# A change to a kernel

A Trainium2 kernel in Tile for eight cores. Each change is traced through the code before it is run; then its result is given, and at the end why.

## The inputs

From the reference program:

~~~python
D_MODEL = 1024
BATCH = 1
SEQ = 256
DEPTH = 1
SB_HEAD_DIM = 64
SB_WIDTH = D_MODEL
SB_HEADS = SB_WIDTH // SB_HEAD_DIM
QUERY_BLOCK = 128
ML_HEADS = 4
ML_WIDTH = D_MODEL
ML_HEAD_DIM = ML_WIDTH // ML_HEADS
ML_CHUNK = 64
CONV_WIDTH = 4
N_EXPERTS = 32
TOP_K = 4
D_FF = D_MODEL
SWIGLU_LIMIT = 7.0
SWIGLU_ALPHA = 1.702
MOE_BLOCK = 128
N_MOD = 6
EPS = 1e-6
IN_SPLIT = (SB_WIDTH, SB_WIDTH, SB_WIDTH, 2 * ML_WIDTH, ML_WIDTH, ML_WIDTH, ML_HEADS, ML_HEADS, D_MODEL, D_MODEL)
N_IN = 3 * SB_WIDTH + 4 * ML_WIDTH + 2 * ML_HEADS + 2 * D_MODEL
kernel_name = "hybrid_stickbreak_mlstm_moe_adaln"
_drawn_inputs = setup_float32
def setup_float32(seed: int = 0) -> dict:
    key = jax.random.key(0)
    ks = jax.random.split(key, 24)
    f32 = jnp.float32
    nrm = lambda k, shape, s: jax.random.normal(k, shape, f32) * s
    return {
        "x": nrm(ks[0], (BATCH, SEQ, D_MODEL), 1.0),
        "c": nrm(ks[1], (BATCH, D_MODEL), 1.0),
        "ada_w": nrm(ks[2], (DEPTH, D_MODEL, N_MOD * D_MODEL), 0.2 * D_MODEL ** -0.5),
        "ada_b": nrm(ks[3], (DEPTH, N_MOD * D_MODEL), 0.02),
        "norm1_g": 1.0 + nrm(ks[4], (DEPTH, D_MODEL), 0.02),
        "w_in": nrm(ks[5], (DEPTH, D_MODEL, N_IN), D_MODEL ** -0.5),
        "conv_w": nrm(ks[6], (DEPTH, CONV_WIDTH, 2 * ML_WIDTH), CONV_WIDTH ** -0.5),
        "conv_b": nrm(ks[7], (DEPTH, 2 * ML_WIDTH), 0.02),
        "ml_b_i": nrm(ks[8], (DEPTH, ML_HEADS), 0.1),
        "ml_b_f": jnp.broadcast_to(jnp.linspace(3.0, 6.0, ML_HEADS, dtype=f32), (DEPTH, ML_HEADS))
                   + nrm(ks[9], (DEPTH, ML_HEADS), 0.1),
        "ml_norm_g": 1.0 + nrm(ks[10], (DEPTH, ML_WIDTH), 0.02),
        "w_branch_a": nrm(ks[11], (DEPTH, SB_WIDTH, D_MODEL), SB_WIDTH ** -0.5),
        "w_branch_b": nrm(ks[12], (DEPTH, ML_WIDTH, D_MODEL), ML_WIDTH ** -0.5),
        "w_out": nrm(ks[13], (DEPTH, D_MODEL, D_MODEL), D_MODEL ** -0.5),
        "norm2_g": 1.0 + nrm(ks[14], (DEPTH, D_MODEL), 0.02),
        "router_w": nrm(ks[15], (DEPTH, D_MODEL, N_EXPERTS), D_MODEL ** -0.5),
        "router_b": nrm(ks[16], (DEPTH, N_EXPERTS), 0.01),
        "expert_w1": nrm(ks[17], (DEPTH, N_EXPERTS, D_MODEL, 2 * D_FF), D_MODEL ** -0.5),
        "expert_b1": nrm(ks[18], (DEPTH, N_EXPERTS, 2 * D_FF), 0.01),
        "expert_w2": nrm(ks[19], (DEPTH, N_EXPERTS, D_FF, D_MODEL), D_FF ** -0.5),
        "expert_b2": nrm(ks[20], (DEPTH, N_EXPERTS, D_MODEL), 0.01),
        "final_g": 1.0 + nrm(ks[21], (D_MODEL,), 0.02),
    }
def setup_float32(seed=0):
    import zlib
    import numpy as np
    out = dict(_drawn_inputs(seed))
    spreads = {}
    factors = {'ada_b': 3.565,
     'norm1_g': 8.0,
     'conv_w': 3.561,
     'conv_b': 200.0,
     'ml_b_i': 200.0,
     'ml_b_f': 3.798,
     'ml_norm_g': 8.0,
     'norm2_g': 8.0,
     'router_b': 8.0,
     'expert_b1': 31.096,
     'expert_b2': 64.0,
     'final_g': 20.906}
    for name, (base, spread) in spreads.items():
        noise = np.random.default_rng([zlib.crc32(name.encode()), seed]).standard_normal(out[name].shape)
        drawn = base * np.exp(spread * noise) if base else spread * noise
        out[name] = jnp.asarray(drawn.astype(out[name].dtype))
    for name, factor in factors.items():
        out[name] = (out[name] * factor).astype(out[name].dtype)
    return out
def setup_inputs():
    return {k: jnp.asarray(v).astype(jnp.bfloat16) for k, v in setup_float32(0).items()}
~~~

## The kernel

This version passes the check below. Parts that the changes do not touch are left out, as marked.

~~~python
from concourse import mybir
import concourse.bass as bass
BF = mybir.dt.bfloat16
F = mybir.dt.float32
ALU = mybir.AluOpType
ACTF = mybir.ActivationFunctionType
G8 = [list(range(8))]
EPS = 1e-6
CAP = 64
DEPTH = 4
NRING = 14
def input_shard_spec():
    ax = ("core_a", "core_b", "hbm")
    return {
        "ada_w": (None, None, ax),
        "expert_w1": (None, ax, None, None),
        "expert_w2": (None, ax, None, None),
        "expert_b1": (None, ax, None),
        "expert_b2": (None, ax, None),
        "w_out": (None, ("core_a", "core_b"), None),
        "ml_norm_g": (None, ("core_a", "core_b")),
    }
def kernel(tc, ins, outs):
    nc = tc.nc
    V, A, P, T, S = nc.vector, nc.scalar, nc.gpsimd, nc.tensor, nc.sync
# ... lines 26 to 29 left out
    hv, pidv = hd, pid
# ... lines 31 to 34 left out
    with sbp as sb, ringp as ring, wkp as wk, psp as ps:
        nps = [0]
        def bank(name, dt=F, n=512, parts=128):
            return ps.tile([parts, n], dt, name=name, tag="bank")
        def t(name, shape, dt=F, tag=None):
            return sb.tile(shape, dt, name=name, tag=tag or name)
        def slot(name, shape, dt=BF):
            return ring.tile(shape, dt, name=name, tag="ring")
        x2v = ins["x"][0]
        rows = t("rows", [56, 128], BF)
        rows2 = t("rows2", [10, 128], BF)
        cwb = t("cwb", [10, 256], BF)
        c8 = t("c8", [8, 128], BF)
        xt = t("xt", [128, 2, 1024], BF, "s1")
        A.dma_start(out=xt[:], in_=x2v.rearrange("(b p) d -> p b d", p=128))
        S.dma_start(out=c8[:], in_=ins["c"][0, :].rearrange("(k p) -> k p", p=128))
# ... lines 51 to 55 left out
        S.dma_start(out=rows[0:48, :], in_=ins["ada_b"][0, :].rearrange("(k p) -> k p", p=128))
        S.dma_start(out=rows[48:56, :], in_=ins["norm1_g"][0, :].rearrange("(k p) -> k p", p=128))
        for j in range(2):
            S.dma_start(out=cwb[4 * j:4 * j + 4, :], in_=ins["conv_w"][0, :, bass.ds(hd * 256 + j * 1024, 256)])
        S.dma_start(out=cwb[8:10, :], in_=ins["conv_b"][0].rearrange("(j f) -> j f", j=2)[:, bass.ds(hd * 256, 256)])
        win = ins["w_in"][0].rearrange("(k p) f -> p k f", p=128)
        SYNC = mybir.DependencyInfo(mybir.DependencyClass.Sync, mybir.DependencyReason.DATA)
        dmas = []
        def big(dst, src):
            h = dst.shape[1] // 2
            for i in range(2):
                d = S.dma_start(out=dst[:, i * h:(i + 1) * h], in_=src[:, i * h:(i + 1) * h])
                if len(dmas) >= DEPTH:
                    tc.add_manual_dep(d.ins, dmas[-DEPTH].ins.name, SYNC, reason="throttle")
                dmas.append(d)
        WQ = slot("WQ", [128, 8, 512])
        WV = slot("WV", [128, 8, 512])
        WX = slot("WX", [128, 8, 512])
        WD = slot("WD", [128, 4096])
# ... lines 75 to 77 left out
        wx, wo = WX[:, :, 0:256], WX[:, :, 256:512]
        wout, wo2 = WD[:, 0:2048].rearrange("p (c f) -> p c f", c=2), WD[:, 2048:4096].rearrange("p (c f) -> p c f", c=2)
        def wload(dst, off):
            big(dst, win[:, :, bass.ds(off, 256)])
        u3 = hd * 256 + up * 3072
        wload(wq, u3)
        wload(wkk, u3 + 1024)
        wif = t("wif", [128, 8, 8], BF)
        S.dma_start(out=wif[:], in_=win[:, :, 7168:7176])
        wload(wv, u3 + 2048)
        wload(wg, hd * 256 + up * 1024 + 7176)
        big(wout, ins["w_out"][0].rearrange("(c p) f -> p c f", p=128))
        def memset(eng, name, shape, dt, val):
            z = t(name, shape, dt)
            eng.memset(z[:], val)
            return z
        def asel(out, in_, pattern, op, fill, base, cm):
            P.affine_select(out=out, in_=in_, pattern=pattern, compare_op=op, fill=fill, base=base, channel_multiplier=cm)
        onesb = memset(V, "onesb", [128, 128], BF, 1.0)
        onesf = memset(V, "onesf", [128, 256], F, 1.0)
        identb = t("identb", [128, 128], BF)
# ... lines 99 to 128 left out
        def load_w1(e, c):
            w = ring.tile([128, 8, 2, 256], BF, name=f"w1_{e}_{c}", tag="ring")
            for g in range(2):
                big(w[:, :, g, :], ins["expert_w1"][0, e].rearrange("(k p) (g c f) -> g c p k f", p=128, g=2, c=4)[g, c])
                if smalls:
                    smalls.pop(0)()
            w1c[e, c] = w
        def load_w2(e, c):
            if e == 3:
                w = ring.tile([128, 2, 8, 256], BF, name=f"w2_{e}_{c}", tag="ring")
                for g in range(2):
                    big(w[:, g], ins["expert_w2"][0, e].rearrange("(k p) (q f) -> q p k f", p=128, q=4)[2 * c + g])
            else:
                w = ring.tile([128, 4, 1024], BF, name=f"w2_{e}_{c}", tag="ring")
                for g in range(2):
                    big(w[:, 2 * g:2 * g + 2, :], ins["expert_w2"][0, e].rearrange("(c k p) f -> c p k f", p=128, c=4)[2 * c + g])
            w2c[e, c] = w
# ... lines 146 to 151 left out
        b2 = t("b2", [4, 1024], BF)
        def small0():
            S.dma_start(out=rw[:], in_=ins["router_w"][0].rearrange("(k p) e -> p k e", p=128))
            S.dma_start(out=rb[:], in_=ins["router_b"][0:1, :])
        def small1():
            for q in range(4):
                S.dma_start(out=xo[q * 32:(q + 1) * 32, :], in_=x2v[bass.ds(pid * 32, 32), q * 256:(q + 1) * 256])
        def small2():
            P.memset(b1[:], 0.0)
            S.dma_start(out=fgr[:], in_=ins["final_g"][:].rearrange("(q f) -> q f", q=4))
            S.dma_start(out=b1[0:4, :], in_=ins["expert_b1"][0])
            S.dma_start(out=b2[:], in_=ins["expert_b2"][0])
        def small3():
            S.dma_start(out=rows2[0:8, :], in_=ins["norm2_g"][0, :].rearrange("(k p) -> k p", p=128))
            S.dma_start(out=rows2[8:10, :], in_=ins["ml_norm_g"][0, :].rearrange("(k p) -> k p", p=128))
            S.dma_start(out=bif[0:1, :], in_=ins["ml_b_i"][0:1, :])
            S.dma_start(out=bif[32:33, :], in_=ins["ml_b_f"][0:1, :])
# ... lines 169 to 185 left out
        for b in range(2):
            sq = t(f"sq{b}", [128, 1024], BF, f"g{b}")
            if b:
                V.tensor_tensor_reduce(sq[:], xt[:, b, :], xt[:, b, :], 1.0, 0.0, ALU.mult, ALU.add, ssq[:, b:b + 1])
            else:
                A.activation(sq[:], xt[:, b, :], ACTF.Square, accum_out=ssq[:, b:b + 1])
        ms = t("ms", [128, 2])
        V.tensor_scalar(ms[:], ssq[:], 1.0 / 1024, EPS, op0=ALU.mult, op1=ALU.add)
        rst = t("rst", [128, 2])
        P.tensor_tensor(rst[:], ms[:], nhalf[:, 0:2], op=ALU.pow)
        dgh = t("dgh", [128, 2, 128], BF)
        dgl = t("dgl", [128, 2, 128], BF)
        for b in range(2):
            V.tensor_scalar(dgh[:, b], identf[:], rst[:, b:b + 1], None, op0=ALU.mult)
            V.scalar_tensor_tensor(dgl[:, b], identf[:], rst[:, b:b + 1], dgh[:, b], op0=ALU.mult, op1=ALU.subtract)
        xnp = []
        def mod_proj():
            mps = bank("mps")
            for j in range(6):
                for k in range(8):
                    T.matmul(mps[:, 2 * j:2 * j + 2], adaw[k // 4][:, k % 4, j * 128:(j + 1) * 128], chl[:, k, :], start=(k == 0), stop=(k == 7))
            mymod = t("mymod", [128, 6])
            V.tensor_reduce(mymod[:], mps[:, 0:12].rearrange("p (j h) -> p j h", h=2), axis=mybir.AxisListType.X, op=ALU.add)
            modg = t("modg", [128, 8, 6])
            return mymod, modg
        for k2 in range(4):
            if k2 == 2:
                mymod, modg = mod_proj()
            xp = bank(f"xp{k2}")
            n = 0
            for k in (2 * k2, 2 * k2 + 1):
                for b in range(2):
                    for dg in (dgh, dgl):
                        T.matmul(xp[:, (k % 2) * 256 + b * 128:(k % 2) * 256 + b * 128 + 128], xt[:, b, k * 128:(k + 1) * 128], dg[:, b], start=(n == 0), stop=(n == 7), skip_group_check=True)
                        n += 1
            xnp.append(xp)
        xn = [xnp[k // 2][:, (k % 2) * 256:(k % 2 + 1) * 256] for k in range(8)]
        with tc.collective(replica_groups=G8, shared_outs=[modg[:]], sems=1) as co:
            (r,) = co.sems
            inc = co.remote_dma_broadcast_einops(modg[:], mymod[:], remote_sem=r, repeat="R p f -> S p R f")
            co.wait_inc(r, inc, acquire=[modg[:]])
        cps2 = bank("cps2", BF, 1024)
        T.transpose(cps2[:, 0:56], rows[:], identb[0:56, 0:56])
        for c in range(2):
            T.transpose(cps2[:, 64 + 16 * c:74 + 16 * c], cwb[:, c * 128:(c + 1) * 128], identb[0:10, 0:10])
        cols = t("cols", [128, 56])
        V.tensor_copy(cols[:], cps2[:, 0:56])
        ccol = t("ccol", [128, 32])
        V.tensor_copy(ccol[:, 0:10], cps2[:, 64:74])
        V.tensor_copy(ccol[:, 16:26], cps2[:, 80:90])
        load_w1(0, 0)
        load_w1(0, 1)
        mod = t("mod", [128, 48])
        V.tensor_tensor(mod[:], modg[:].rearrange("p r f -> p (r f)"), cols[:, 0:48], op=ALU.add)
        A1 = t("A1", [128, 8])
        V.scalar_tensor_tensor(A1[:], mod[:, 8:16], 1.0, cols[:, 48:56], op0=ALU.add, op1=ALU.mult)
        hh = t("hh", [128, 8, 256], BF, "s3")
        hl = t("hl", [128, 8, 256], BF, "s2")
        for k in range(8):
            if k // 2 == 1:
                V.tensor_scalar(hh[:, k, :], xn[k], A1[:, k:k + 1], mod[:, k:k + 1], op0=ALU.mult, op1=ALU.add)
            else:
                A.activation(hh[:, k, :], xn[k], ACTF.Identity, scale=A1[:, k:k + 1], bias=mod[:, k:k + 1])
        wsel = memset(P, "wsel", [128, 8, 33], BF, 0.0)
        V.tensor_copy(wsel[:, :, 0:1], wif[:, :, bass.ds(hv, 1)])
        V.tensor_copy(wsel[:, :, 32:33], wif[:, :, bass.ds(hv + 4, 1)])
        def projT(dst, w, c, lo=False):
            n = 16 if lo else 8
            for i in range(n):
                k = i // 2 if lo else i
                hx = hl if (lo and i % 2) else hh
                T.matmul(dst, w[:, k, c * 128:(c + 1) * 128], hx[:, k, :], start=(i == 0), stop=(i == n - 1))
        def projV(dst):
            for b in range(2):
                for k in range(8):
                    T.matmul(dst[:, b * 256:(b + 1) * 256], hh[:, k, b * 128:(b + 1) * 128], wv[:, k, :], start=(k == 0), stop=(k == 7))
        yab = t("yab", [128, 2, 256], BF)
        vsb = t("vsb", [128, 2, 256], BF)
        def after(b_, a_):
            tc.add_manual_dep(b_.ins, a_.ins.name, mybir.DependencyInfo(mybir.DependencyClass.NoSync, mybir.DependencyReason.SCHED_ONLY), reason="order")
        onesw = memset(V, "onesw", [128, 512], BF, 0.0)
        def warm(n):
            wb = bank("wb")
            for i in range(n):
                T.matmul(wb[:], identb[:], onesw[:], start=True, stop=True)
        thg = t("thg", [128, 512], F)
        mrow = t("mrow", [8, 256])
        gps_ = {}
        def early_prep(part):
            if part == 0:
                gp = bank("gp")
                gps_[0] = gp
                for c in range(2):
                    projT(gp[:, c * 256:(c + 1) * 256], wg, c)
                mrp = bank("mrp")
                T.transpose(mrp[0:8, 0:128], mod[:, 16:24], identf[:])
                T.transpose(mrp[0:8, 128:256], mod[:, 40:48], identf[:])
                V.tensor_scalar(mrow[:, 0:128], mrp[0:8, 0:128], 0.5, None, op0=ALU.mult)
                V.tensor_copy(mrow[:, 128:256], mrp[0:8, 128:256])
                return
            for j in range(2):
                gb_ = bank("gb_")
                for k in range(4):
                    T.matmul(gb_[:, k * 128:(k + 1) * 128], selr[:, j * 4 + k, :], mrow[:, 0:128], start=True, stop=True)
                V.tensor_tensor(wo2[:, :, j * 512:(j + 1) * 512], wout[:, :, j * 512:(j + 1) * 512], gb_[:].unsqueeze(1).broadcast_to([128, 2, 512]), op=ALU.mult)
        def gate_tanh():
            A.activation(thg[:], gps_[0][:], ACTF.Tanh, scale=0.5)
        def attention():
            S.dma_start(out=wx, in_=ins["w_branch_a"][0, :, bass.ds(hd * 256, 256)].rearrange("(k p) f -> p k f", p=128))
            warm(6)
            qks = [bank(f"qk{c}") for c in range(2)]
            for k in range(8):
                for c in range(2):
                    for i, w in enumerate((wq, wkk)):
                        T.matmul(qks[c][:, i * 256:(i + 1) * 256], w[:, k, c * 128:(c + 1) * 128], hh[:, k, :], start=(k == 0 and i == 0), stop=False, skip_group_check=True)
            for k in range(8):
                h3 = wk.tile([128, 256], F, name="h3")
                V.scalar_tensor_tensor(h3[:], xn[k], A1[:, k:k + 1], hh[:, k, :], op0=ALU.mult, op1=ALU.subtract)
                if k % 2:
                    A.activation(hl[:, k, :], h3[:], ACTF.Identity, bias=mod[:, k:k + 1])
                else:
                    V.tensor_scalar(hl[:, k, :], h3[:], mod[:, k:k + 1], None, op0=ALU.add)
            pre = t("pre", [1, 2])
# ... lines 309 to 325 left out
            for c in range(2):
# ... lines 327 to 332 left out
                for hx in range(2):
                    z = z2[hx]
                    T.matmul(z[:, 0:128], identb[:], negm[:], start=False, stop=False, skip_group_check=True)
                    T.matmul(z[:, 256:384], identb[:], negm[:], start=False, stop=False, skip_group_check=True)
                    z4[c, hx] = z
            for c in range(2):
                if c:
                    early_prep(0)
                for hx in range(2):
                    z = z4[c, hx]
                    sph = t(f"sph{c}{hx}", [128, 384], BF, f"a{2 * c + hx}")
                    A.activation(sph[:], z[:, 0:384], ACTF.Softplus)
                    spz = t(f"spz{c}{hx}", [128, 384], F, f"g{2 * c + hx}")
                    last = A.activation(spz[:], z[:, 0:384], ACTF.Softplus)
                    spl = wk.tile([128, 384], BF, name="spl")
                    V.tensor_tensor(spl[:], spz[:], sph[:], op=ALU.subtract)
# ... lines 349 to 353 left out
            pre2 = t("pre2", [1, 2])
            ex0 = A.activation(pre2[:], onesf[0:1, 0:2], ACTF.Exp)
            after(ex0, last)
            for c, hx, z, yp in zs:
                aT = t(f"aT{c}{hx}", [128, 384], BF, f"g{2 * c + hx}")
                after(A.activation(aT[:], z[:, 0:384], ACTF.Exp), ex0)
                sl = slice(hx * 64, hx * 64 + 64)
                vs = slice(c * 128 + hx * 64, c * 128 + hx * 64 + 64)
                T.matmul(yp[sl, 0:256], vsb[:, 0, vs], aT[:, 0:256], start=True, stop=False, skip_group_check=True)
                T.matmul(yp[sl, 128:256], vsb[:, 1, vs], aT[:, 256:384], start=False, stop=True, skip_group_check=True)
                if hx:
                    V.tensor_copy(yab[:, c, :], yp[:, 0:256])
            gate_tanh()
        zs = []
        def mlstm():
            warm(6)
            wdiag = t("wdiag", [128, 2, 10, 128], BF, "s6")
            for c in range(2):
                for i in range(10):
                    V.tensor_scalar(wdiag[:, c, i, :], identb[:], ccol[:, 16 * c + i:16 * c + i + 1], None, op0=ALU.mult)
            S.dma_start(out=wo, in_=win[:, :, bass.ds(hd * 256 + 6144, 256)])
            S.dma_start(out=wx, in_=ins["w_branch_b"][0, :, bass.ds(hd * 256, 256)].rearrange("(k p) f -> p k f", p=128))
            ngh = t("ngh", [128, 2])
            cps4 = bank("cps4", BF, 1024)
            T.transpose(cps4[:, 0:10], rows2[:], identb[0:10, 0:10])
            V.tensor_scalar(ngh[:], cps4[:, 8:10], 0.5, None, op0=ALU.mult)
            gps = bank("gps")
            for k in range(8):
                T.matmul(gps[0:33, 0:256], wsel[:, k, :], hh[:, k, :], start=(k == 0), stop=(k == 7))
            cps_ = []
            for n_, w in enumerate((wq, wkk)):
                cp = bank(f"cp{n_}")
                for c in range(2):
                    projT(cp[:, c * 256:(c + 1) * 256], w, c)
                cps_.append(cp)
            vps = bank("vps2")
            projV(vps)
# ... lines 391 to 423 left out
            for n_, (w, c0) in enumerate(((wq, 0), (wkk, 8))):
# ... lines 425 to 432 left out
                for c in range(2):
# ... lines 434 to 436 left out
                    for tap in (2, 1, 0):
                        d = 3 - tap
                        T.matmul(o[:, d:256], wdiag[:, c, 4 * n_ + tap, :], cs[:, c, 0:256 - d], start=False, stop=(tap == 0 and c == 1), skip_group_check=True)
                th = t(f"th{n_}", [128, 512], F, f"g{3 if n_ else 0}")
                A.activation(th[:], cv[:], ACTF.Tanh, scale=0.5)
                V.scalar_tensor_tensor(dst[:].rearrange("p c t -> p (c t)"), th[:], 1.0, cv[:], op0=ALU.add, op1=ALU.mult)
                qks.append(dst)
            mq, mk = qks
            op_ = bank("op_")
            for c in range(2):
                projT(op_[:, c * 256:(c + 1) * 256], wo, c)
            tho = t("tho", [128, 512], F, "g0")
            A.activation(tho[:], op_[:], ACTF.Tanh, scale=0.5)
            sps = bank("sps")
            for c in range(2):
                T.matmul(sps[:, 0:256], mk[:, c, 0:128], mq[:, c, :], start=(c == 0), stop=False, skip_group_check=True)
            for c in range(2):
                T.matmul(sps[:, 256:384], mk[:, c, 128:256], mq[:, c, 128:256], start=False, stop=(c == 1), skip_group_check=True)
            ST = t("ST", [128, 384], BF, "zb0")
            V.scalar_tensor_tensor(ST[:], sps[:, 0:384], 1.0 / 64, Wd[:], op0=ALU.mult, op1=ALU.mult)
            num = bank("num")
            dps = bank("dps")
            for c in range(2):
                T.matmul(num[:, c * 256:c * 256 + 256], vsb[:, 0, c * 128:(c + 1) * 128], ST[:, 0:256], start=(c == 0), stop=False, skip_group_check=True)
                T.matmul(num[:, c * 256 + 128:c * 256 + 256], vsb[:, 1, c * 128:(c + 1) * 128], ST[:, 256:384], start=False, stop=(c == 1), skip_group_check=True)
            T.matmul(dps[:, 0:1], ST[:, 0:128], onesb[:, 0:1], start=True, stop=False, skip_group_check=True)
            T.matmul(dps[:, 1:2], ST[:, 128:256], onesb[:, 0:1], start=False, stop=False, skip_group_check=True)
            T.matmul(dps[:, 1:2], ST[:, 256:384], onesb[:, 0:1], start=False, stop=False, skip_group_check=True)
            nsq = t("nsq", [128, 512], BF, "zb1")
            A.activation(nsq[:], num[:], ACTF.Square)
            for b in range(2):
                for c in range(2):
                    T.matmul(dps[:, 2 + b:3 + b], nsq[:, c * 256 + b * 128:c * 256 + b * 128 + 128], onesq[:, 0:1], start=False, stop=(b == 1 and c == 1), skip_group_check=True)
            early_prep(0)
            dab = t("dab", [128, 2])
            A.activation(dab[:], dps[:, 0:2], ACTF.Abs)
            V.tensor_tensor(dab[:], dab[:], emt[:], op=ALU.max)
            dsq = t("dsq", [128, 2])
            V.scalar_tensor_tensor(dsq[:], dab[:], EPS, dab[:], op0=ALU.mult, op1=ALU.mult)
            V.tensor_tensor(dsq[:], dps[:, 2:4], dsq[:], op=ALU.add)
            rh = t("rh", [128, 2])
            P.tensor_tensor(rh[:], dsq[:], nhalf[:], op=ALU.pow)
            rhb = bank("rhb")
            for b in range(2):
                dg = wk.tile([128, 128], F, name="dg")
# ... lines 482 to 491 left out
        with tc.If(up < 1) as cmp:
            attention()
        with cmp.Else():
            mlstm()
        with tc.collective(replica_groups=G8, shared_outs=[yall[:]], sems=1) as co:
            (r,) = co.sems
            inc = co.remote_dma_broadcast_einops(yall[:], yab[:], remote_sem=r, repeat="R p c f -> S p R c f")
            co.wait_inc(r, inc, acquire=[yall[:]])
        cps3 = bank("cps3", BF, 1024)
        T.transpose(cps3[:, 0:10], rows2[:], identb[0:10, 0:10])
        col2 = t("col2", [128, 10])
        V.tensor_copy(col2[:], cps3[:, 0:10])
        early_prep(1)
        warm(6)
        ysel = t("ysel", [128, 4, 512], BF, "s2")
        yav = yall[:].rearrange("p (h u) c t -> p h u (c t)", u=2)
        for i in range(2):
            V.tensor_copy(ysel[:, 2 * i:2 * i + 2, :], yav[:, 2 * i:2 * i + 2, bass.ds(up, 1), :].rearrange("p h u t -> p (h u) t"))
        mp = bank("mp")
        for c in range(2):
# ... lines 512 to 529 left out
        def late_prep():
# ... lines 531 to 546 left out
            V.tensor_copy(rw3[:], rw[:])
            V.tensor_tensor(rwf[:], rw3[:], A2[:].unsqueeze(2).broadcast_to([128, 8, 32]), op=ALU.mult)
            V.tensor_copy(rwh[:, :, 0:32], rwf[:])
            V.tensor_tensor(rwh[:, :, 32:64], rwf[:], rwh[:, :, 0:32], op=ALU.subtract)
            rbf = t("rbf", [1, 32])
            rbps = bank("rbps")
            for k in range(8):
                T.matmul(rbps[0:1, 0:32], mod[:, 24 + k:25 + k], rw3[:, k, :], start=(k == 0), stop=(k == 7))
            V.tensor_tensor(rbf[:], rbps[0:1, 0:32], rb[:], op=ALU.add)
            T.matmul(rbps[0:32, 64:96], onesf[0:1, 0:32], rbf[:], start=True, stop=True, skip_group_check=True)
            rbb = t("rbb", [32, 32])
            V.tensor_copy(rbb[:], rbps[0:32, 64:96])
            return gq, g2f, A2, rwh, rbb
        ra = t("ra", [128, 8, 256], BF, "s4")
        with tc.collective(replica_groups=G8, shared_outs=[ra[:]], sems=1) as co:
            (r,) = co.sems
            inc = co.remote_dma_broadcast_einops(ra[:], ymix[:].rearrange("p q b f -> p (q b) f"), remote_sem=r, rearrange="R (S u) c f -> S (c u) R f", sizes=dict(c=8, u=16))
            co.wait_inc(r, inc, acquire=[ra[:]])
        gq, g2f, A2, rwh, rbb = late_prep()
        xr = bank("xr")
        for k in range(8):
            T.matmul(xr[:, 0:256], identb[:], ra[:, k, :], start=(k == 0), stop=(k == 7))
        x2 = t("x2", [128, 256])
        V.tensor_tensor(x2[:], xr[:, 0:256], xo[:], op=ALU.add)
        def rms_scale(xx, name, toks=False):
            sqs = t(name + "q", [128, 256], F, "d1")
            s1 = t(name + "s", [128, 1])
# ... lines 574 to 596 left out
        X2 = t("X2", [128, 8, 256], BF, "s2")
        Wall = t("Wall", [128, 2, 32])
        with tc.collective(replica_groups=G8, shared_outs=[X2[:], Wall[:]], sems=2) as co:
# ... lines 600 to 622 left out
            inc1 = co.remote_dma_broadcast_einops(Wall[:], Wt[:], remote_sem=r1, repeat="R (b u) e -> S (R u) b e", sizes=dict(b=2, u=16))
            co.wait_inc(r0, inc, acquire=[X2[:]])
            co.wait_inc(r1, inc1, acquire=[Wall[:]])
        Wo = t("Wo", [128, 2, 4])
        V.tensor_copy(Wo[:], Wall[:, :, bass.ds(pidv * 4, 4)])
# ... lines 628 to 633 left out
        pm = t("pm", [128, 2, 4])
        V.scalar_tensor_tensor(pm[:, 0], mk_[:, 0], -1000.0, pp[:, 0:4], op0=ALU.mult, op1=ALU.add)
        V.scalar_tensor_tensor(pm[:, 1], mk_[:, 1], -1000.0, pp[:, 0:4], op0=ALU.mult, op1=ALU.add)
        V.tensor_tensor(pm[:, 1], pm[:, 1], mk_[:, 0], op=ALU.add)
        Sm = t("Sm", [128, 2, 4, CAP], BF)
        for b in range(2):
            V.tensor_tensor(Sm[:, b], iot[:].unsqueeze(1).broadcast_to([128, 4, CAP]), pm[:, b].unsqueeze(2).broadcast_to([128, 4, CAP]), op=ALU.is_equal)
        hg = t("hg", [128, 8, 4 * CAP], BF, "s3")
        for k in range(8):
            g_ = bank("g_")
            for b in range(2):
                T.matmul(g_[:, 0:4 * CAP], X2[:, (k // 2) * 2 + b, (k % 2) * 128:(k % 2 + 1) * 128], Sm[:, b].rearrange("p e n -> p (e n)"), start=(b == 0), stop=(b == 1))
            if k % 2:
                A.activation(hg[:, k, :], g_[:, 0:4 * CAP], ACTF.Identity, scale=A2[:, k:k + 1], bias=mod[:, 24 + k:25 + k])
            else:
                V.tensor_scalar(hg[:, k, :], g_[:, 0:4 * CAP], A2[:, k:k + 1], mod[:, 24 + k:25 + k], op0=ALU.mult, op1=ALU.add)
        for e in range(4):
            for c in range(4):
                if (e, c) not in w1c:
                    load_w1(e, c)
            for c in range(2):
                load_w2(e, c)
        def prep_combine():
            Wh = t("Wh", [128, 2, 4])
            V.tensor_scalar(Wh[:], Wo[:], 0.5, None, op0=ALU.mult)
            SW = t("SW", [128, 2, 4, 2, CAP], BF, "g0")
            for b in range(2):
                for d in range(2):
                    V.tensor_tensor(SW[:, b, :, d, :], Sm[:, b], Wh[:, b].unsqueeze(2).broadcast_to([128, 4, CAP]), op=ALU.mult)
            SWT = t("SWT", [128, 2, 4, 128], BF, "g1")
            for b in range(2):
                sp2 = bank("sp2", BF, 1024)
                for e in range(4):
                    T.transpose(sp2[:, e * 128:(e + 1) * 128], SW[:, b, e].rearrange("p d n -> p (d n)"), identb[:])
                V.tensor_copy(SWT[:, b].rearrange("p e t -> p (e t)"), sp2[:, 0:512])
            wtp = bank("wtp")
            for b in range(2):
                T.transpose(wtp[0:4, b * 128:(b + 1) * 128], Wo[:, b, :], identf[:])
            WT4 = t("WT4", [4, 2, 128], BF)
            V.tensor_copy(WT4[:].rearrange("p b t -> p (b t)"), wtp[0:4, 0:256])
            acc = [[bank(f"acc{b}{j}") for j in range(2)] for b in range(2)]
            for b in range(2):
                for j in range(2):
                    T.matmul(acc[b][j][:], WT4[:, b, :], b2[:, j * 512:(j + 1) * 512], start=True, stop=False, skip_group_check=True)
            return SWT, acc
        for e in range(4):
            act = wk.tile([128, 8, CAP], BF, name="act")
            xe = hg[:, :, e * CAP:(e + 1) * CAP]
            for c in range(4):
                w = w1c[e, c]
                gl = bank("gl")
                for g in range(2):
                    for j in range(2):
                        dst = gl[:, (g * 2 + j) * CAP:(g * 2 + j + 1) * CAP]
                        for k in range(8):
                            T.matmul(dst, w[:, k, g, j * 128:(j + 1) * 128], xe[:, k, :], start=(k == 0), stop=False)
                        T.matmul(dst, b1[:, g * 1024 + c * 256 + j * 128:g * 1024 + c * 256 + (j + 1) * 128], e4[:, e, :], start=False, stop=True)
                n = 2 * CAP
                gt = wk.tile([128, n], F, name="gt")
                V.tensor_scalar(gt[:], gl[:, 0:n], 7.0, None, op0=ALU.min)
                tg = wk.tile([128, n], F, name="tg")
                A.activation(tg[:], gt[:], ACTF.Tanh, scale=0.851)
                lt = wk.tile([128, n], F, name="lt")
                V.tensor_scalar(lt[:], gl[:, n:2 * n], -7.0, 7.0, op0=ALU.max, op1=ALU.min)
                V.scalar_tensor_tensor(gt[:], tg[:], 1.0, gt[:], op0=ALU.add, op1=ALU.mult)
                V.scalar_tensor_tensor(act[:, 2 * c:2 * c + 2, :].rearrange("p c n -> p (c n)"), lt[:], 1.0, gt[:], op0=ALU.add, op1=ALU.mult)
            if e == 0:
                SWT, acc = prep_combine()
            if e == 3:
                break
            yt = bank("yt")
            for k in range(8):
                for j in range(2):
                    T.matmul(yt[j * 64:j * 64 + CAP, :], act[:, k, :], w2c[e, k // 4][:, k % 4, j * 512:(j + 1) * 512], start=(k == 0), stop=(k == 7), skip_group_check=True)
            ys = wk.tile([128, 512], BF, name="ys")
            for j in range(2):
                V.tensor_tensor(ys[j * 64:j * 64 + CAP, :], yt[j * 64:j * 64 + CAP, :], g2f[j * 64:j * 64 + CAP, j * 512:(j + 1) * 512], op=ALU.mult)
            for b in range(2):
                for j in range(2):
# ... lines 713 to 715 left out
        with tc.collective(replica_groups=G8, shared_outs=[ra2[:]], sems=4) as co:
            incs = []
            for q in range(4):
# ... lines 719 to 723 left out
                yz = wk.tile([128, 256], BF, name="yz")
# ... lines 725 to 733 left out
            for q in range(4):
                co.wait_inc(co.sems[q], incs[q], acquire=[ra2[q * 32:(q + 1) * 32]])
        x3 = bank("x3")
        T.matmul(x3[:, 0:256], identf[:], x2[:], start=True, stop=False)
# ... lines 738 to 740 left out
        sq3 = t("sq3", [128, 256], F, "d1")
        A.activation(sq3[:], x3[:, 0:256], ACTF.Square, accum_out=s3[:])
        sp3 = bank("sp3")
        T.matmul(sp3[:, 0:1], bones[:].rearrange("p a b -> p (a b)"), s3[:], start=True, stop=True)
        me3 = t("me3", [128, 1])
        V.tensor_scalar(me3[:], sp3[:, 0:1], EPS, None, op0=ALU.add)
        r3 = t("r3", [128, 1])
        P.tensor_tensor(r3[:], me3[:], nhalf[:, 0:1], op=ALU.pow)
        fo = t("fo", [128, 256], BF)
        V.scalar_tensor_tensor(fo[:], x3[:, 0:256], r3[:], gq[:], op0=ALU.mult, op1=ALU.mult)
        fall = t("fall", [128, 8, 256], BF, "s6")
        with tc.collective(replica_groups=G8, shared_outs=[fall[:]], sems=2) as co:
            incs = [co.remote_dma_broadcast_einops(fall[i * 64:(i + 1) * 64], fo[i * 64:(i + 1) * 64], remote_sem=co.sems[i], repeat="R p f -> S p R f") for i in range(2)]
            for i in range(2):
                co.wait_inc(co.sems[i], incs[i], acquire=[fall[i * 64:(i + 1) * 64]])
        for q in range(4):
            (A if q % 2 else S).dma_start(out=outs[0][0][:, q * 256:(q + 1) * 256].rearrange("(r t) f -> t r f", t=32), in_=fall[q * 32:(q + 1) * 32])
~~~

## The check

Each version is built for the chip and then run in the instruction-level simulator with its race detector on. The run must end, and the outputs must be finite and agree with the reference within bounds. A version can fail by a data race, a semaphore race, a deadlock, NaN or inf, wrong values, a read of memory that it has not written, or a refusal by the build. The simulator fills memory that was never written with NaN and refuses most reads of bytes that still belong to an earlier tile. Tile gives a tile its slot at its first write; tiles of one tag take their slots in the order in which the code first writes them, while other ready work may be reordered; a deadlock over slots is found when the kernel is built. The race detector takes semaphore waits and drains, with what follows from them, as order. Queue order serves between TensorE's matmuls and transposes, except in the row-tile case below; on another engine it does not order a compute instruction's write after an earlier compute instruction's read, whatever the distance. It also counts as data races, when nothing orders them, two engines on one PSUM bank and 32-partition quadrant, reads included; two matmuls from different row tiles of one tiling mode into one bank and quadrant; and two Pool instructions in which different Q7 cores both read or both write the same 16 partitions, the cores being counted from each operand's start partition. A wait on an engine's compute instruction covers its earlier compute instructions. Most reads of SBUF or PSUM bytes last written under another tensor's name are refused, padding included.

## Change 1, to the kernel above

~~~diff
--- before.py
+++ after.py
@@ -198,7 +198,6 @@
         for b in range(2):
             V.tensor_scalar(dgh[:, b], identf[:], rst[:, b:b + 1], None, op0=ALU.mult)
             V.scalar_tensor_tensor(dgl[:, b], identf[:], rst[:, b:b + 1], dgh[:, b], op0=ALU.mult, op1=ALU.subtract)
-        xnp = []
         def mod_proj():
             mps = bank("mps")
             for j in range(6):
@@ -208,47 +207,52 @@
             V.tensor_reduce(mymod[:], mps[:, 0:12].rearrange("p (j h) -> p j h", h=2), axis=mybir.AxisListType.X, op=ALU.add)
             modg = t("modg", [128, 8, 6])
             return mymod, modg
-        for k2 in range(4):
-            if k2 == 2:
-                mymod, modg = mod_proj()
-            xp = bank(f"xp{k2}")
+        mymod, modg = mod_proj()
+        xnp = [bank(f"xp{k2}") for k2 in range(2)]
+        def norm_x(k2):
+            xp = xnp[k2]
             n = 0
             for k in (2 * k2, 2 * k2 + 1):
                 for b in range(2):
                     for dg in (dgh, dgl):
                         T.matmul(xp[:, (k % 2) * 256 + b * 128:(k % 2) * 256 + b * 128 + 128], xt[:, b, k * 128:(k + 1) * 128], dg[:, b], start=(n == 0), stop=(n == 7), skip_group_check=True)
                         n += 1
-            xnp.append(xp)
-        xn = [xnp[k // 2][:, (k % 2) * 256:(k % 2 + 1) * 256] for k in range(8)]
+        norm_x(0)
+        norm_x(1)
         with tc.collective(replica_groups=G8, shared_outs=[modg[:]], sems=1) as co:
             (r,) = co.sems
             inc = co.remote_dma_broadcast_einops(modg[:], mymod[:], remote_sem=r, repeat="R p f -> S p R f")
             co.wait_inc(r, inc, acquire=[modg[:]])
-        cps2 = bank("cps2", BF, 1024)
-        T.transpose(cps2[:, 0:56], rows[:], identb[0:56, 0:56])
-        for c in range(2):
-            T.transpose(cps2[:, 64 + 16 * c:74 + 16 * c], cwb[:, c * 128:(c + 1) * 128], identb[0:10, 0:10])
-        cols = t("cols", [128, 56])
-        V.tensor_copy(cols[:], cps2[:, 0:56])
-        ccol = t("ccol", [128, 32])
-        V.tensor_copy(ccol[:, 0:10], cps2[:, 64:74])
-        V.tensor_copy(ccol[:, 16:26], cps2[:, 80:90])
         load_w1(0, 0)
         load_w1(0, 1)
+        cols = t("cols", [128, 56])
+        ccol = t("ccol", [128, 32])
         mod = t("mod", [128, 48])
-        V.tensor_tensor(mod[:], modg[:].rearrange("p r f -> p (r f)"), cols[:, 0:48], op=ALU.add)
         A1 = t("A1", [128, 8])
-        V.scalar_tensor_tensor(A1[:], mod[:, 8:16], 1.0, cols[:, 48:56], op0=ALU.add, op1=ALU.mult)
         hh = t("hh", [128, 8, 256], BF, "s3")
         hl = t("hl", [128, 8, 256], BF, "s2")
-        for k in range(8):
-            if k // 2 == 1:
-                V.tensor_scalar(hh[:, k, :], xn[k], A1[:, k:k + 1], mod[:, k:k + 1], op0=ALU.mult, op1=ALU.add)
-            else:
-                A.activation(hh[:, k, :], xn[k], ACTF.Identity, scale=A1[:, k:k + 1], bias=mod[:, k:k + 1])
         wsel = memset(P, "wsel", [128, 8, 33], BF, 0.0)
-        V.tensor_copy(wsel[:, :, 0:1], wif[:, :, bass.ds(hv, 1)])
-        V.tensor_copy(wsel[:, :, 32:33], wif[:, :, bass.ds(hv + 4, 1)])
+        def front():
+            del xnp[2:]
+            for k2 in (2, 3):
+                xnp.append(bank(f"xp{k2}"))
+                norm_x(k2)
+            xn = [xnp[k // 2][:, (k % 2) * 256:(k % 2 + 1) * 256] for k in range(8)]
+            cps2 = bank("cps2", BF, 1024)
+            T.transpose(cps2[:, 0:56], rows[:], identb[0:56, 0:56])
+            for c in range(2):
+                T.transpose(cps2[:, 64 + 16 * c:74 + 16 * c], cwb[:, c * 128:(c + 1) * 128], identb[0:10, 0:10])
+            V.tensor_copy(cols[:], cps2[:, 0:56])
+            V.tensor_copy(ccol[:, 0:10], cps2[:, 64:74])
+            V.tensor_copy(ccol[:, 16:26], cps2[:, 80:90])
+            V.tensor_tensor(mod[:], modg[:].rearrange("p r f -> p (r f)"), cols[:, 0:48], op=ALU.add)
+            V.scalar_tensor_tensor(A1[:], mod[:, 8:16], 1.0, cols[:, 48:56], op0=ALU.add, op1=ALU.mult)
+            for k in range(8):
+                if k // 2 == 1:
+                    V.tensor_scalar(hh[:, k, :], xn[k], A1[:, k:k + 1], mod[:, k:k + 1], op0=ALU.mult, op1=ALU.add)
+                else:
+                    A.activation(hh[:, k, :], xn[k], ACTF.Identity, scale=A1[:, k:k + 1], bias=mod[:, k:k + 1])
+            return xn
         def projT(dst, w, c, lo=False):
             n = 16 if lo else 8
             for i in range(n):
@@ -263,11 +267,10 @@
         vsb = t("vsb", [128, 2, 256], BF)
         def after(b_, a_):
             tc.add_manual_dep(b_.ins, a_.ins.name, mybir.DependencyInfo(mybir.DependencyClass.NoSync, mybir.DependencyReason.SCHED_ONLY), reason="order")
-        onesw = memset(V, "onesw", [128, 512], BF, 0.0)
-        def warm(n):
+        def warm(n, src):
             wb = bank("wb")
             for i in range(n):
-                T.matmul(wb[:], identb[:], onesw[:], start=True, stop=True)
+                T.matmul(wb[:], identb[:], src, start=True, stop=True)
         thg = t("thg", [128, 512], F)
         mrow = t("mrow", [8, 256])
         gps_ = {}
@@ -292,7 +295,7 @@
             A.activation(thg[:], gps_[0][:], ACTF.Tanh, scale=0.5)
         def attention():
             S.dma_start(out=wx, in_=ins["w_branch_a"][0, :, bass.ds(hd * 256, 256)].rearrange("(k p) f -> p k f", p=128))
-            warm(6)
+            xn = front()
             qks = [bank(f"qk{c}") for c in range(2)]
             for k in range(8):
                 for c in range(2):
@@ -336,8 +339,6 @@
                     T.matmul(z[:, 256:384], identb[:], negm[:], start=False, stop=False, skip_group_check=True)
                     z4[c, hx] = z
             for c in range(2):
-                if c:
-                    early_prep(0)
                 for hx in range(2):
                     z = z4[c, hx]
                     sph = t(f"sph{c}{hx}", [128, 384], BF, f"a{2 * c + hx}")
@@ -363,10 +364,13 @@
                 T.matmul(yp[sl, 128:256], vsb[:, 1, vs], aT[:, 256:384], start=False, stop=True, skip_group_check=True)
                 if hx:
                     V.tensor_copy(yab[:, c, :], yp[:, 0:256])
+            early_prep(0)
             gate_tanh()
         zs = []
         def mlstm():
-            warm(6)
+            front()
+            V.tensor_copy(wsel[:, :, 0:1], wif[:, :, bass.ds(hv, 1)])
+            V.tensor_copy(wsel[:, :, 32:33], wif[:, :, bass.ds(hv + 4, 1)])
             wdiag = t("wdiag", [128, 2, 10, 128], BF, "s6")
             for c in range(2):
                 for i in range(10):
@@ -374,9 +378,6 @@
             S.dma_start(out=wo, in_=win[:, :, bass.ds(hd * 256 + 6144, 256)])
             S.dma_start(out=wx, in_=ins["w_branch_b"][0, :, bass.ds(hd * 256, 256)].rearrange("(k p) f -> p k f", p=128))
             ngh = t("ngh", [128, 2])
-            cps4 = bank("cps4", BF, 1024)
-            T.transpose(cps4[:, 0:10], rows2[:], identb[0:10, 0:10])
-            V.tensor_scalar(ngh[:], cps4[:, 8:10], 0.5, None, op0=ALU.mult)
             gps = bank("gps")
             for k in range(8):
                 T.matmul(gps[0:33, 0:256], wsel[:, k, :], hh[:, k, :], start=(k == 0), stop=(k == 7))
@@ -443,10 +444,7 @@
                 qks.append(dst)
             mq, mk = qks
             op_ = bank("op_")
-            for c in range(2):
-                projT(op_[:, c * 256:(c + 1) * 256], wo, c)
-            tho = t("tho", [128, 512], F, "g0")
-            A.activation(tho[:], op_[:], ACTF.Tanh, scale=0.5)
+            projT(op_[:, 0:256], wo, 0)
             sps = bank("sps")
             for c in range(2):
                 T.matmul(sps[:, 0:256], mk[:, c, 0:128], mq[:, c, :], start=(c == 0), stop=False, skip_group_check=True)
@@ -454,6 +452,11 @@
                 T.matmul(sps[:, 256:384], mk[:, c, 128:256], mq[:, c, 128:256], start=False, stop=(c == 1), skip_group_check=True)
             ST = t("ST", [128, 384], BF, "zb0")
             V.scalar_tensor_tensor(ST[:], sps[:, 0:384], 1.0 / 64, Wd[:], op0=ALU.mult, op1=ALU.mult)
+            cps4 = bank("cps4", BF, 1024)
+            T.transpose(cps4[:, 0:10], rows2[:], identb[0:10, 0:10])
+            V.tensor_scalar(ngh[:], cps4[:, 8:10], 0.5, None, op0=ALU.mult)
+            projT(op_[:, 256:512], wo, 1)
+            tho = t("tho", [128, 512], F, "g0")
             num = bank("num")
             dps = bank("dps")
             for c in range(2):
@@ -467,6 +470,7 @@
             for b in range(2):
                 for c in range(2):
                     T.matmul(dps[:, 2 + b:3 + b], nsq[:, c * 256 + b * 128:c * 256 + b * 128 + 128], onesq[:, 0:1], start=False, stop=(b == 1 and c == 1), skip_group_check=True)
+            A.activation(tho[:], op_[:], ACTF.Tanh, scale=0.5)
             early_prep(0)
             dab = t("dab", [128, 2])
             A.activation(dab[:], dps[:, 0:2], ACTF.Abs)
@@ -502,7 +506,7 @@
         col2 = t("col2", [128, 10])
         V.tensor_copy(col2[:], cps3[:, 0:10])
         early_prep(1)
-        warm(6)
+        warm(8, wo2[:, 1, 512:1024])
         ysel = t("ysel", [128, 4, 512], BF, "s2")
         yav = yall[:].rearrange("p (h u) c t -> p h u (c t)", u=2)
         for i in range(2):
@@ -556,6 +560,7 @@
             T.matmul(rbps[0:32, 64:96], onesf[0:1, 0:32], rbf[:], start=True, stop=True, skip_group_check=True)
             rbb = t("rbb", [32, 32])
             V.tensor_copy(rbb[:], rbps[0:32, 64:96])
+            warm(3, wo2[:, 1, 512:1024])
             return gq, g2f, A2, rwh, rbb
         ra = t("ra", [128, 8, 256], BF, "s4")
         with tc.collective(replica_groups=G8, shared_outs=[ra[:]], sems=1) as co:
@@ -639,14 +644,19 @@
         for b in range(2):
             V.tensor_tensor(Sm[:, b], iot[:].unsqueeze(1).broadcast_to([128, 4, CAP]), pm[:, b].unsqueeze(2).broadcast_to([128, 4, CAP]), op=ALU.is_equal)
         hg = t("hg", [128, 8, 4 * CAP], BF, "s3")
-        for k in range(8):
-            g_ = bank("g_")
-            for b in range(2):
-                T.matmul(g_[:, 0:4 * CAP], X2[:, (k // 2) * 2 + b, (k % 2) * 128:(k % 2 + 1) * 128], Sm[:, b].rearrange("p e n -> p (e n)"), start=(b == 0), stop=(b == 1))
-            if k % 2:
-                A.activation(hg[:, k, :], g_[:, 0:4 * CAP], ACTF.Identity, scale=A2[:, k:k + 1], bias=mod[:, 24 + k:25 + k])
-            else:
-                V.tensor_scalar(hg[:, k, :], g_[:, 0:4 * CAP], A2[:, k:k + 1], mod[:, 24 + k:25 + k], op0=ALU.mult, op1=ALU.add)
+        warm(6, X2[:, 0:2, :].rearrange("p a f -> p (a f)"))
+        def gather(e0, e1):
+            lo, hi = e0 * CAP, e1 * CAP
+            n = hi - lo
+            for k in range(8):
+                g_ = bank("g_")
+                for b in range(2):
+                    T.matmul(g_[:, 0:n], X2[:, (k // 2) * 2 + b, (k % 2) * 128:(k % 2 + 1) * 128], Sm[:, b, e0:e1].rearrange("p e n -> p (e n)"), start=(b == 0), stop=(b == 1))
+                if k % 2:
+                    A.activation(hg[:, k, lo:hi], g_[:, 0:n], ACTF.Identity, scale=A2[:, k:k + 1], bias=mod[:, 24 + k:25 + k])
+                else:
+                    V.tensor_scalar(hg[:, k, lo:hi], g_[:, 0:n], A2[:, k:k + 1], mod[:, 24 + k:25 + k], op0=ALU.mult, op1=ALU.add)
+        gather(0, 1)
         for e in range(4):
             for c in range(4):
                 if (e, c) not in w1c:
@@ -671,11 +681,13 @@
                 T.transpose(wtp[0:4, b * 128:(b + 1) * 128], Wo[:, b, :], identf[:])
             WT4 = t("WT4", [4, 2, 128], BF)
             V.tensor_copy(WT4[:].rearrange("p b t -> p (b t)"), wtp[0:4, 0:256])
+            return SWT, WT4
+        def init_acc():
             acc = [[bank(f"acc{b}{j}") for j in range(2)] for b in range(2)]
             for b in range(2):
                 for j in range(2):
                     T.matmul(acc[b][j][:], WT4[:, b, :], b2[:, j * 512:(j + 1) * 512], start=True, stop=False, skip_group_check=True)
-            return SWT, acc
+            return acc
         for e in range(4):
             act = wk.tile([128, 8, CAP], BF, name="act")
             xe = hg[:, :, e * CAP:(e + 1) * CAP]
@@ -697,8 +709,11 @@
                 V.tensor_scalar(lt[:], gl[:, n:2 * n], -7.0, 7.0, op0=ALU.max, op1=ALU.min)
                 V.scalar_tensor_tensor(gt[:], tg[:], 1.0, gt[:], op0=ALU.add, op1=ALU.mult)
                 V.scalar_tensor_tensor(act[:, 2 * c:2 * c + 2, :].rearrange("p c n -> p (c n)"), lt[:], 1.0, gt[:], op0=ALU.add, op1=ALU.mult)
+                if e == 0 and c == 1:
+                    SWT, WT4 = prep_combine()
+                    gather(1, 4)
             if e == 0:
-                SWT, acc = prep_combine()
+                acc = init_acc()
             if e == 3:
                 break
             yt = bank("yt")
@@ -749,9 +764,9 @@
         fo = t("fo", [128, 256], BF)
         V.scalar_tensor_tensor(fo[:], x3[:, 0:256], r3[:], gq[:], op0=ALU.mult, op1=ALU.mult)
         fall = t("fall", [128, 8, 256], BF, "s6")
-        with tc.collective(replica_groups=G8, shared_outs=[fall[:]], sems=2) as co:
-            incs = [co.remote_dma_broadcast_einops(fall[i * 64:(i + 1) * 64], fo[i * 64:(i + 1) * 64], remote_sem=co.sems[i], repeat="R p f -> S p R f") for i in range(2)]
-            for i in range(2):
-                co.wait_inc(co.sems[i], incs[i], acquire=[fall[i * 64:(i + 1) * 64]])
+        with tc.collective(replica_groups=G8, shared_outs=[fall[:]], sems=4) as co:
+            incs = [co.remote_dma_broadcast_einops(fall[i * 32:(i + 1) * 32], fo[i * 32:(i + 1) * 32], remote_sem=co.sems[i], repeat="R p f -> S p R f") for i in range(4)]
+            for i in range(4):
+                co.wait_inc(co.sems[i], incs[i], acquire=[fall[i * 32:(i + 1) * 32]])
         for q in range(4):
             (A if q % 2 else S).dma_start(out=outs[0][0][:, q * 256:(q + 1) * 256].rearrange("(r t) f -> t r f", t=32), in_=fall[q * 32:(q + 1) * 32])
~~~

### Trace

1. The hunks, in order.
- a: `xnp = []` goes.
- b: `mod_proj()` runs first. `xp0`, `xp1` (tag "bank") stay ahead of the branch; `xp2`, `xp3`, `cps2`, `cols`, `ccol`, `mod`, `A1` and `hh` (tag "s3") are filled in `front()`.
- c: `onesw` goes and `warm` takes `src`.
- d: `attention` calls `front()`; `early_prep(0)` moves to its end.
- e: `mlstm` calls `front()`; the `wsel` copies move in; `cps4`/`ngh`, half of `op_` and `tho` move later.
- f: `warm(8, ...)` and `warm(3, ...)` read `wo2`; `warm(6, ...)` reads `X2`.
- g: the gather is split into columns 0:64 and 64:256 of `hg`.
- h: `prep_combine` moves to e=0, c=1; `init_acc` follows e=0.
- i: `fall` is sent in four 32-partition parts with 4 semaphores.

2. Normalisation matmuls. For `norm_x(0)`, k=0,1, b=0,1 and dgh/dgl give 8 matmuls, n=0..7; start is set at n=0 and stop at n=7. Destinations run over columns 0:128, 128:256, 256:384, 384:512. After n=0 clears the bank's bits, each column block is overwritten by its dgh matmul and added to by its dgl matmul. The Trainium skill's PSUM page states this rule of one clear per bank, with later disjoint columns overwriting on clear bits. For k2=3, k=6,7 and the same columns follow, so the last trip is right too.

3. Does the Else branch see the right banks? `del xnp[2:]` leaves xp0, xp1; the loop appends xp2 then xp3, and `norm_x(2)` finds `xnp[2]`. The second trace of `front()` makes fresh tiles. `attention` takes `xn = front()`, so `h3` reads the If branch's own list. `mlstm` drops the list; no printed `mlstm` line names `xn`. Sound.

4. Unwritten names. `cols`, `ccol`, `mod`, `A1`, `hh` are written by `front()` in both branches before any printed reader. `ccol` feeds `wdiag` after `front()`. `mod` is read later by `early_prep` and the gather; whichever branch a core takes, it has been written. `yab` and `mrow` are likewise handles made outside and filled inside. `wsel` is cleared on Pool outside, its columns 0 and 32 are copied in `mlstm`, and its only printed reader, the `gps` matmul, is in `mlstm`, after those copies. `rows2` is filled by `small3` through the `load_w1` calls before the branch, given that `smalls` holds the four functions; its making is left out.

5. Banks in `attention`. Each `bank` is one 2 KiB bank, and PSUM has 8. After `front()`: xp0..xp3 and cps2, 5; cps2 ends with the `ccol` copies; qk0 and qk1 make 6 beside the four xp. The `h3` reads then end `xp2` and `xp3`. Later come four `z` and two `yp`, at most 6 live. Question: if xp0 and xp1, whose last reader in code is now in the Else branch, kept their slots through the If branch, is there room? 2 + 6 = 8, which just fits. The old place of `early_prep(0)`, between c=0 and c=1, would have added `gp` there; it now comes after the Exp reads, when z banks have ended. So either treatment of xp0 and xp1 leaves room on the printed lines. Lines 309 to 332 and 349 to 353 are partly left out, so their bank use cannot be counted.

6. Banks in `mlstm`. The `hh` reads end `xp2` and `xp3` early. Late in the branch come `op_`, `sps`, `cps4`, `num`, `dps`; `sps` ends at `ST`, `cps4` at `ngh`, `op_` at `tho`, which is before `early_prep(0)` asks for `gp` and `mrp`. Even without any early end that is 7. No wait goes round: of the banks, `tho` needs only `op_` with the two projT halves.

7. `op_` halves. `projT(op_[:, 0:256], wo, 0)` closes with stop at i=7; the second half's start clears the bits of the whole bank, not its data, and nothing accumulates into 0:256 afterwards. `tho` follows both halves in code. `ngh` is now written after `ST`; its readers lie in left-out lines of `mlstm`, so a reader in lines 391 to 436 cannot be ruled out from print. Its value is half of `ml_norm_g`, a factor for the final normalised output, which is formed after `rh`.

8. Longer-lived SBUF tiles. `xt` (tag "s1"), `dgh` and `dgl` are now read inside the branches. Between the old reads and the branch, the printed new tiles use tags s3, s2, ring and their own names, not s1. Left-out branch lines might use s1; the rest is unseen. `wif` and `modg` keep tags of their own.

9. `early_prep(0)` at the end of `attention` reads `wg`, `hh`, `mod`; printed writes in the branch go to `wx`, a part of WX, not `wg`'s loaded half. `gate_tanh()` follows, so `gps_[0]` is this branch's `gp`. `early_prep(1)` reads `mrow` after the branch.

10. Warm operands. `wo2[:, 1, 512:1024]` is columns 3584:4096 of WD, 512 bf16 values, one output bank. `early_prep(1)` at j=1 writes `wo2[:, :, 512:1024]` on the Vector engine before `warm(8, ...)`; Tile sets the wait. In `late_prep` WD stays held longer: could a ring tile starve? Of the expert weights only `load_w1(0, 0)` and `(0, 1)` are printed before it, beside `WQ`, `WV`, `WX` and `WD`, against NRING=14; the bulk load loop comes after `late_prep`, and `warm(3)` needs no later ring tile. No cycle appears. `X2[:, 0:2, :]` is contiguous [128, 512], and `co.wait_inc(r0, inc, acquire=[X2[:]])` precedes it. The matmul results are never read, as `wb` has no reader.

11. Gather. `gather(0, 1)`: n=64, writes `hg[:, k, 0:64]` for k=0..7; e=0 reads `xe` 0:64 only. `gather(1, 4)` at e=0, c=1: n=192, `Sm[:, b, 1:4]` flattens to 192 columns, writes 64:256. Expert 1 reads 64:128 and expert 3 reads 192:256, both after it in code. `X2`, tag s2, stays live to there; the printed later tiles do not take s2. `g_[:, 0:n]` is 768 bytes per partition at n=192, inside one bank.

12. Combine. At c=1 `SWT, WT4 = prep_combine()` binds the kernel's names; `init_acc` reads that `WT4` when called after c=3. Four acc banks start then; with `gl`, `yt` and the later tiles the load for e=1..3 is what it was. During c=1 no acc bank exists yet, so `sp2`, `wtp` and `g_` have more room. Start flags in acc come before each accumulation, and `acc` exists before `yt` is combined.

13. Final exchange. i=0 sends partitions 0:32 with sem 0; i=3 sends 96:128 with sem 3. Each wait uses its own semaphore and increment, and acquires exactly the part that the output DMA for q=i reads. The `ra2` collective also has `sems=4` with 32-partition acquires, so no semaphore is shared between parts. The four parts cover 0:128 once.

14. Weighing. No printed line gives an unordered pair, an unwritten read or a wrong index. The riskiest new access is the use of xp0 and xp1 across both branches, in bank space; the end placement of `early_prep(0)` keeps the printed peak within 8 even on the worst treatment. Remaining doubt lies in left-out bank and tag uses in the branches and in the readers of `ngh`. The forecast is a pass.

Verdict before the run: it passes the check (chance of passing: 77 in 100).

### Result

The version passed the check.

## Why change 1 passed

A near version deadlocked:

~~~text
concourse.bass_interp.DeadlockException: Deadlock detected!
Tile z11_514 (needed by I-516, InstMatmult from kernel.py::332) is waiting for a slot of tag 'bank' of pool 'ps' (bufs=8); all of that tag's slots are held by cps2_322, xp0_273, xp1_274, xp2_275, xp3_276, z00_503, z01_504, z10_513.
If the tiles on a line above must be live at the same time, raise bufs= for their tag or give some of them another tag.
Core 0, ins I-518, InstMatmult from kernel.py::332 deadlocked waiting for instruction I-516, InstMatmult from kernel.py::332 to start in instruction I-518
[cut]
~~~

From that version to this one:

~~~diff
--- before.py
+++ after.py
@@ -209,5 +209,5 @@
             return mymod, modg
         mymod, modg = mod_proj()
-        xnp = [bank(f"xp{k2}") for k2 in range(4)]
+        xnp = [bank(f"xp{k2}") for k2 in range(2)]
         def norm_x(k2):
             xp = xnp[k2]
@@ -220,5 +220,4 @@
         norm_x(0)
         norm_x(1)
-        xn = [xnp[k // 2][:, (k % 2) * 256:(k % 2 + 1) * 256] for k in range(8)]
         with tc.collective(replica_groups=G8, shared_outs=[modg[:]], sems=1) as co:
             (r,) = co.sems
@@ -227,5 +226,4 @@
         load_w1(0, 0)
         load_w1(0, 1)
-        cps2 = bank("cps2", BF, 1024)
         cols = t("cols", [128, 56])
         ccol = t("ccol", [128, 32])
@@ -236,6 +234,10 @@
         wsel = memset(P, "wsel", [128, 8, 33], BF, 0.0)
         def front():
-            norm_x(2)
-            norm_x(3)
+            del xnp[2:]
+            for k2 in (2, 3):
+                xnp.append(bank(f"xp{k2}"))
+                norm_x(k2)
+            xn = [xnp[k // 2][:, (k % 2) * 256:(k % 2 + 1) * 256] for k in range(8)]
+            cps2 = bank("cps2", BF, 1024)
             T.transpose(cps2[:, 0:56], rows[:], identb[0:56, 0:56])
             for c in range(2):
@@ -251,4 +253,5 @@
                 else:
                     A.activation(hh[:, k, :], xn[k], ACTF.Identity, scale=A1[:, k:k + 1], bias=mod[:, k:k + 1])
+            return xn
         def projT(dst, w, c, lo=False):
             n = 16 if lo else 8
@@ -293,5 +296,5 @@
         def attention():
             S.dma_start(out=wx, in_=ins["w_branch_a"][0, :, bass.ds(hd * 256, 256)].rearrange("(k p) f -> p k f", p=128))
-            front()
+            xn = front()
             qks = [bank(f"qk{c}") for c in range(2)]
             for k in range(8):
~~~

The easiest place to break was bank space in `attention`. Every tile from `bank` shares one tag with eight slots, and a tile keeps its slot until its last accessor has finished.

In the near version `xp0` to `xp3` and `cps2` were all created before the branch, and `front()` used them in both arms. Inside the If arm they were still held while scores were being built. The message lists the holders: `cps2_322`, `xp0_273`, `xp1_274`, `xp2_275`, `xp3_276`, `z00_503`, `z01_504`, `z10_513`. That is five outer tiles plus three z tiles, eight of eight, so `z11_514` has no slot. The likely reason is that the Else arm's uses keep an outer tile unreleased through the If arm; the message names the holders, not why.

The passing version creates `xp2`, `xp3` and `cps2` per arm, through `xnp.append(bank(f"xp{k2}"))` after `del xnp[2:]`, and `cps2 = bank("cps2", BF, 1024)` inside `front()`. Each arm's tiles can then end in that arm. Only `xp0` and `xp1` span both. Two plus at most four z tiles and two yp tiles is at most eight, which fits, on the printed lines. `xn = front()` hands `h3` its own arm's `xp2` and `xp3`.

On a chip. No chip run of this version is shown, and a pass in the simulator leaves that open.

The trace in hindsight. The forecast was right. Step 5 decided it: it asked whether `xp0` and `xp1` stay held through the If arm and counted "2 + 6 = 8, which just fits". The near version's message supports that treatment, with the outer tiles still held at `z11_514`.

Step 6 says "Even without any early end that is 7." That count is right for the tiles it names: `op_`, `sps`, `cps4`, `num`, `dps` with `gp` and `mrp` are seven, and the step had already ended `xp2` and `xp3` at the `hh` reads; `xp0` and `xp1`, which span both arms, come on top. The branch fits because the earlier tiles end first.

Steps 5, 7 and 8 rested partly on left-out lines; the pass settles those for this build, including readers of `ngh` and users of "s1".

To carry over. When work on pooled tiles moves into the two arms of an If, count tiles created outside and used in both arms as held through both arms, and add each arm's own peak before comparing with the tag's slots.
